# A change to a kernel

A Trainium2 kernel in raw Bass. Each change is traced through the code before it is run; then its result is given, and at the end why.

## The inputs

From the reference program:

~~~python
D_MODEL = 1024
BATCH = 1
SEQ = 512
DEPTH = 1
HEAD_DIM = 64
A_Q_HEADS = 8
A_KV_HEADS = 2
A_GROUP = A_Q_HEADS // A_KV_HEADS
B_GROUPS = ((128, 1), (512, 4), (2048, 16))
B_HEADS_PER_GROUP = 4
B_HEADS = B_HEADS_PER_GROUP * len(B_GROUPS)
GRID_W = 64
ROPE_THETA = 10000.0
Q_BLOCK = 128
N_EXPERTS = 16
EXPERT_FF = 1024
EC_CAPACITY_FACTOR = 2
NORM_EPS = 1e-6
NEG_INF = -1e30
A_Q_W = A_Q_HEADS * HEAD_DIM
A_KV_W = A_KV_HEADS * HEAD_DIM
B_W = B_HEADS * HEAD_DIM
B_OUT_W = B_HEADS_PER_GROUP * HEAD_DIM
N_IN = A_Q_W + 2 * A_KV_W + 3 * B_W + 2 * D_MODEL
kernel_name = "hybrid_gqa2drope_dilated_alibi_ecmoe"
_drawn_inputs = setup_inputs
def setup_inputs(seed: int = 0) -> dict:
    key = jax.random.key(seed)
    ks = jax.random.split(key, 16)
    f32 = jnp.float32
    nrm = lambda k, shape, fan_in: jax.random.normal(k, shape, f32) * (fan_in ** -0.5)
    gain = lambda k, shape: 1.0 + 0.02 * jax.random.normal(k, shape, f32)
    return {
        "x": jax.random.normal(ks[0], (BATCH, SEQ, D_MODEL), f32),
        "norm1_g": gain(ks[1], (DEPTH, D_MODEL)),
        "w_in": nrm(ks[2], (DEPTH, D_MODEL, N_IN), D_MODEL),
        "b_gates": 0.1 * jax.random.normal(ks[3], (DEPTH, 2 * D_MODEL), f32),
        "q_norm_g": gain(ks[4], (DEPTH, HEAD_DIM)),
        "k_norm_g": gain(ks[5], (DEPTH, HEAD_DIM)),
        "w_o_a": nrm(ks[6], (DEPTH, A_Q_W, D_MODEL), A_Q_W),
        "w_o_b": nrm(ks[7], (DEPTH, B_OUT_W, D_MODEL), B_OUT_W),
        "w_out": nrm(ks[8], (DEPTH, D_MODEL, D_MODEL), D_MODEL),
        "norm2_g": gain(ks[9], (DEPTH, D_MODEL)),
        "w_router": nrm(ks[10], (DEPTH, D_MODEL, N_EXPERTS), D_MODEL),
        "w_gate": nrm(ks[11], (DEPTH, N_EXPERTS, D_MODEL, EXPERT_FF), D_MODEL),
        "w_up": nrm(ks[12], (DEPTH, N_EXPERTS, D_MODEL, EXPERT_FF), D_MODEL),
        "w_down": nrm(ks[13], (DEPTH, N_EXPERTS, EXPERT_FF, D_MODEL), EXPERT_FF),
        "normf_g": gain(ks[14], (D_MODEL,)),
    }
def setup_inputs(seed=0):
    import zlib
    import numpy as np
    out = dict(_drawn_inputs(seed))
    spreads = {}
    factors = {'norm1_g': 7.175,
     'b_gates': 7.675,
     'q_norm_g': 8.0,
     'k_norm_g': 8.0,
     'norm2_g': 3.278,
     'normf_g': 2.876}
    for name, (base, spread) in spreads.items():
        noise = np.random.default_rng([zlib.crc32(name.encode()), seed]).standard_normal(out[name].shape)
        drawn = base * np.exp(spread * noise) if base else spread * noise
        out[name] = __import__('jax').numpy.asarray(drawn.astype(out[name].dtype))
    for name, factor in factors.items():
        out[name] = (out[name] * factor).astype(out[name].dtype)
    return out
~~~

## The kernel

This version passes the check below. Parts that the changes do not touch are left out, as marked.

~~~python
import math
from contextlib import ExitStack
import numpy as np
import concourse.bass as bass
from concourse import mybir
ALU = mybir.AluOpType
ACT = mybir.ActivationFunctionType
F32 = mybir.dt.float32
F32R = mybir.dt.float32r
AX = mybir.AxisListType.X
P = 128
SEQ = 512
D = 1024
NT = SEQ // P
KC = D // P
HD = 64
# ... lines 17 to 19 left out
B_HPG = 4
B_HEADS = NG * B_HPG
A_Q_W, A_KV_W, B_W = A_HEADS * HD, A_KV * HD, B_HEADS * HD
NE = 16
FF = 1024
CAP = 2 * SEQ // NE
# ... lines 26 to 33 left out
COL_BK = COL_BQ + B_W
COL_BV = COL_BK + B_W
COL_GA = COL_BV + B_W
COL_GB = COL_GA + D
# ... lines 38 to 43 stand in the diff
    out = [("a", i) for i in range((A_Q_W + 2 * A_KV_W) // P)]
    out += [("v", i) for i in range(B_W // P)]
    for hp in range(B_HPG // 2):
        out += [(kind, g, hp) for kind in "qk" for g in range(NG)]
    for j in range(KC):
        out += [("ga", j), ("gb", j), ("wo", j)]
    return out + [("out", i) for i in range(D // P)]
def encoder_block(nc, x, norm1_g, w_in, b_gates, q_norm_g, k_norm_g, w_o_a, w_o_b, w_out, norm2_g,
                  w_router, w_gate, w_up, w_down, normf_g, identity, rope, distance, slots, out):
    strips = strips_in_order()
    at = {s: n for n, s in enumerate(strips)}
# ... lines 55 to 60 left out
    OA, OB = A_Q_W // P, B_HPG * HD // P
    base = (nc.sbuf_base + 31) // 32 * 32
    def sb(name, shape, kib, dt=F32):
        return nc.alloc_sbuf_tensor_at(name, [P] + shape, dt, offset=base + int(kib * KIB))
    hT_hi = sb("hT_hi", [KC, SEQ], 0, F32R)
    hT_lo = sb("hT_lo", [KC, SEQ], 16, F32R)
    w_raw = sb("w_raw", [RING, KC, P], 32)
    w_hi = sb("w_hi", [RING, KC, P], 48, F32R)
    w_lo = sb("w_lo", [RING, KC, P], 64, F32R)
# ... lines 70 to 74 left out
    W0 = 111.5
# ... lines 76 to 90 left out
    q_parts = sb("q_parts", [2, A_HEADS, 2, HD], W0, F32R)
    k_parts = sb("k_parts", [2, A_KV, 3, HD], W0 + 8, F32R)
    squares = sb("squares", [D], W0 + 60)
    zA = sb("zA", [NT, A_HEADS + A_KV, HD], W0 + 60)
    qB = sb("qB", [NG, 2, SEQ], W0 + 60, F32R)
    kB = sb("kB", [2, NG, 2, SEQ], W0 + 72, F32R)
    qB_next = sb("qB_next", [2, SEQ], 105.5, F32R)
    stage_e = sb("stage_e", [2, SEQ], W0 + 60)
    m_a = sb("m_a", [SEQ], W0 + 48)
    m_b = sb("m_b", [SEQ], W0 + 50)
# ... lines 101 to 106 stand in the diff
    aff_wide = sb("aff_wide", [NT, 32], 111)
    aff = aff_wide[:, :, 0:NE]
    aff_parts = sb("aff_parts", [NT, NE, 2], 110.5, F32R)
    pos = sb("pos", [NT, NE], 109.75)
    slot_id = sb("slot_id", [CAP], 110)
    logit = sb("logit", [NT, NE], 110.25)
    w_rt = sb("w_rt", [KC, NE], 110.5)
    w_rt_wide = sb("w_rt_wide", [KC, 32], W0 + 28)
    four_parts = sb("four_parts", [2, P], W0 + 29)
    four_sum = sb("four_sum", [NE], W0 + 30)
# ... lines 117 to 127 left out
    HALF = KC // 2
# ... lines 129 to 151 left out
    g2 = small[:, 8:16]
    g2_rows = small[:, 192:200]
    bg = small[:, 16:32]
    ssq, rstd = small[:, 32:36], small[:, 36:40]
# ... lines 156 to 159 left out
    ssq_half = small[:, 184:192]
    gq, gk = sb("gq", [HD], W0 + 70), sb("gk", [HD], W0 + 70.25)
    with ExitStack() as ctx:
# ... lines 163 to 165 left out
        bank = [psum[:, i, :] for i in range(8)]
# ... lines 167 to 193 left out
        proj_done = sem("proj_done")
        proj_read_act = sem("proj_read_act")
        proj_read_dve = sem("proj_read_dve")
        dve_step = sem("dve_step")
# ... lines 198 to 210 left out
        pv_done = sem("pv_done")
# ... lines 212 to 219 left out
        m_lo_done = sem("m_lo_done")
# ... lines 221 to 240 left out
        sexp_done = sem("sexp_done")
        aff_done = sem("aff_done")
# ... lines 243 to 273 left out
        ssq3_summed = sem("ssq3_summed")
        rstd3 = sem("rstd3")
        fin_done = sem("fin_done")
        out_written = sem("out_written")
# ... lines 278 to 293 stand in the diff
        def probs_of(u):
            return (probs_a if u < NA else probs_b)[u % 3]
        def wait_probs_free(eng, u):
            before = u - 3 if u < NA else max(u - 3, NA - 1)
            if before >= 0:
# ... lines 299 to 305 stand in the diff
        PAIRS = NE // 2
        def part_at(p, matrix, h, e, k):
            return 2 * (len(HALVES) * p + HALVES.index((matrix, h, e))) + k // PART
        def parted(half):
# ... lines 310 to 318 left out
        def wait_part_used(eng, m):
            eng.wait_ge(w_slot_used[place_of(m)], turn_of(m) + 1)
        def wait_place_free(eng, m):
            if turn_of(m):
                eng.wait_ge(w_slot_used[place_of(m)], turn_of(m))
        def wait_part_in(eng, m):
# ... lines 325 to 327 left out
            eng.wait_ge(w_slot_in[place_of(m)], 16 * len(own))
# ... lines 329 to 347 left out
        def wait_sum(eng, c, f):
            if c in SUM_BANKS:
                eng.wait_ge(scattered, 8 * (PAIRS - 1) + LAST_PIECES.index((c, f)) + 1)
            else:
                eng.wait_ge(added, 8 * (PAIRS - 1) + f + 1)
        LOW_BY_POOL = [(3, 0), (2, 1), (3, 1)]
        def xin_count(p, f):
            return 2 * p + f + 2
        def wait_split(eng, n):
# ... lines 357 to 362 stand in the diff
            if kind in "av":
                eng.wait_ge(proj_done, g_at[("tok", kind, i // 2, NT - 1)] + 1)
            elif kind in "qk":
# ... lines 366 to 373 stand in the diff
        @block.sync
        def _(sp):
            def load_x(c):
                sp.dma_start(x_in[:, c, :], x_t[:, c, :]).then_inc(x_tile_in[c], 16)
            def load_strip(n):
                s = strips[n]
                if n >= RING:
                    wait_split(sp, n - RING)
                raw = w_raw[:, n % RING]
                done = w_raw_in[n % RING]
                if s[0] == "wo":
                    cols = slice(P * s[1], P * (s[1] + 1))
                    sp.dma_start(raw[:, 0:OA, :], w_oa_k[:, :, cols]).then_inc(done, 16)
                    sp.dma_start(raw[:, OA:OA + OB, :], w_ob_k[:, :, cols]).then_inc(done, 16)
# ... lines 388 to 418 left out
            for n in range(len(strips)):
                load_strip(n)
                if n == 1:
                    for c in range(1, NT):
                        load_x(c)
# ... lines 424 to 430 stand in the diff
                    sp.wait_ge(proj_done, g_at[("gate", KC - 1, 1)] + 1)
                    load_half(1)
            load_half(2)
            sp.wait_ge(m_lo_done, KC)
            load_half(3)
            wait_split(sp, len(strips) - 1)
            load_half(4)
            sp.wait_ge(proj_done, len(groups))
# ... lines 439 to 447 left out
        def _(pool):
            pool.memset(neg_half, -0.5).then_inc(neg_half_set, 1)
            pool.memset(aff_wide[:, :, NE:2 * NE], 0.0).then_inc(masks_set, 1)
            pool.wait_ge(neg_half_set, 1)
            def power(sums, into, n, width, counted, done, first):
                pool.tensor_scalar(into, sums, 1.0 / width, EPS, ALU.mult, ALU.add).then_inc(counted, 1)
                pool.wait_ge(counted, first + 1)
# ... lines 455 to 482 left out
            for i, c in enumerate(LAST_TILES):
                pool.wait_ge(ssq3, 2 * i + 2)
                pool.tensor_tensor(ssq[:, c:c + 1], ssq_half[:, 2 * c:2 * c + 1], ssq_half[:, 2 * c + 1:2 * c + 2],
                                   ALU.add).then_inc(ssq3_summed, 1)
# ... lines 487 to 489 left out
        def _(act_):
            act_.dma_start(ident[:, :], identity).then_inc(ident_in, 16)
            act_.dma_start(g1_row[0:1, :], norm1_g).then_inc(g1_in, 16)
            def square_x(c):
# ... lines 494 to 496 left out
                act_.activation(squares[:, :], x_in[:, c, :], ACT.Square,
                                accum_out=ssq[:, c:c + 1]).then_inc(sumsq_done, 1)
            def high_hT(c):
                act_.wait_ge(x_turned, c + 1)
                act_.activation(hT_hi[:, :, P * c:P * c + P], turned_two[c % 2], ACT.Copy).then_inc(hT_hi_done, 1)
# ... lines 502 to 508 stand in the diff
            square_x(0)
            split_hi(0)
            split_hi(1)
# ... lines 512 to 528 left out
            act_.dma_start(w_rt[:, :, :], w_router[0].rearrange("(k p) e -> p k e", p=P)).then_inc(router_in, 16)
            act_.dma_start(slot_id[:, :], slots).then_inc(router_in, 16)
            def read_tok(kind, p, c):
                n = g_at[("tok", kind, p, c)]
                src = bank[bank_of[n]][:, 0:2 * P]
                act_.wait_ge(proj_done, n + 1)
                if kind == "v":
                    act_.activation(vB[:, c, 2 * P * p:2 * P * (p + 1)], src, ACT.Copy)\
                        .then_inc(proj_read_act, 1)
                elif p < 2:
                    act_.activation(zA[:, c, 4 * p:4 * p + 4, :], src.rearrange("p (h d) -> p h d", d=HD),
                                    ACT.Copy).then_inc(proj_read_act, 1)
                else:
                    act_.activation(zA[:, c, 8:10, :], src[:, 0:P].rearrange("p (h d) -> p h d", d=HD), ACT.Copy)
                    act_.activation(vA[:, c, :], src[:, P:2 * P], ACT.Copy).then_inc(proj_read_act, 1)
# ... lines 544 to 574 left out
            def read_probs(u):
                head, c = divmod(u, NT)
                cols = slice(P * c, P * c + P)
                if head >= 2:
                    act_.wait_ge(pv_done, head // 2)
# ... lines 580 to 586 left out
            def read_o(i):
                act_.wait_ge(pv_done, i + 1)
                act_.activation(oT_hi[:, i, :], tp[2][:, :], ACT.Copy).then_inc(o_hi_done, 1)
            def high_col(g, hh):
                _, kind, grp, hp = col_groups[g]
                act_.wait_ge(proj_done, N_TOK + g + 1)
# ... lines 593 to 621 left out
            for hp in range(2):
                first, end = NA + 2 * NT * hp, NA + 2 * NT * (hp + 1)
# ... lines 624 to 629 left out
                for u in range(first, end + 2):
# ... lines 631 to 645 left out
                    for g in range(2) if hp else ():
                        if u == first + filled_at(B_FILL[1], g) + 2:
                            n = g_at[("gate", 0, g)]
                            act_.wait_ge(proj_done, n + 1)
                            act_.activation(stage_e[:, g, :], bank[bank_of[n]], ACT.Copy)\
                                .then_inc(proj_read_act, 1)
                            split_hi(at[("ga", 0)] + g + RING)
            act_.wait_ge(gains_in, 16 * 3)
            for b in range(2):
                act_.wait_ge(proj_read_act, N_TOK + b + 1)
                act_.activation(stage_e[:, b, :], stage_e[:, b, :], ACT.Sigmoid,
# ... lines 657 to 676 stand in the diff
                tile_summed(act_, c, p)
                if n:
# ... lines 679 to 689 stand in the diff
                    act_.wait_ge(logits_done, c - 1)
                act_.activation(h2T[:, c % 2, 0:HALF, :],
                                tp[2 * (c % 2)][:, :].rearrange("p (k i) -> p k i", i=P), ACT.Copy)\
                    .then_inc(h2T_act_done, 1)
# ... lines 694 to 713 left out
            act_.wait_ge(proj_done, len(groups))
# ... lines 715 to 721 left out
            def high_sum(c):
                act_.wait_ge(added, 8 * (PAIRS - 2) + 2 * c + 2)
                act_.activation(sum_hi[:, SUM_TILES.index(c), :], x2[:, c, :], ACT.Copy).then_inc(sum_hi_done, 1)
# ... lines 725 to 732 left out
            def sigmoid(i):
                wait_part_used(act_, part_at(i // 2, w_gate, 1, i % 2, HALF - 1))
# ... lines 735 to 742 left out
            def high_y(p, e):
                wait_part_used(act_, part_at(p, w_down, 1, e, HALF - 1))
# ... lines 745 to 770 left out
            for c in LAST_TILES:
                for f in range(2):
                    cols = slice(SEQ * f, SEQ * f + SEQ)
                    wait_sum(act_, c, f)
                    act_.activation(fin[:, c, cols], sum_of(c, f), ACT.Square,
                                    accum_out=ssq_half[:, 2 * c + f:2 * c + f + 1]).then_inc(ssq3, 1)
        @block.tensor
        def _(pe):
            def split_product(out_, k, n_k, stat, mov):
                (s_hi, s_lo), (m_hi, m_lo) = stat, mov
                pe.matmul(out_, s_hi, m_hi, start=(k == 0), stop=False)
                pe.matmul(out_, s_hi, m_lo, start=False, stop=False)
                return pe.matmul(out_, s_lo, m_hi, start=False, stop=(k == n_k - 1))
# ... lines 784 to 793 left out
            def pp_take(n):
                before = [m for m in range(n) if bank_of[m] == bank_of[n]]
                if before:
                    m = before[-1]
                    if by_act[m]:
# ... lines 799 to 805 stand in the diff
                    wait_split(pe, n0 + 1)
                    pp_take(n)
# ... lines 808 to 815 stand in the diff
                    mm.then_inc(proj_done, 1)
            def tok_group(group, n0, act_parts):
                tok_steps(group, n0, act_parts, 0, KC)
            def col_steps(group, n0, k0, k1):
                n = g_at[group]
                if k0 == 0:
                    wait_split(pe, n0)
                    pp_take(n)
                for k in range(k0, k1):
                    mm = split_product(bank[bank_of[n]], k, KC, [w[:, n0 % RING, k, :] for w in (w_hi, w_lo)],
                                       [t[:, k, :] for t in (hT_hi, hT_lo)])
                if k1 == KC:
                    mm.then_inc(proj_done, 1)
# ... lines 829 to 846 left out
            def first_group(c):
# ... lines 848 to 863 left out
                for k in range(KC):
                    mm = pe.matmul(into, hT_lo[:, k, cols], w_hi[:, s:s + 2, k, :], start=False, stop=(k == KC - 1))
                mm.then_inc(proj_done, 1)
# ... lines 867 to 870 left out
            for f in range(2):
                mm = pe.matmul(bank[2 + f][:, :], ones[0:1, :], g1_row[0:1, SEQ * f:SEQ * f + SEQ],
                               start=True, stop=True)
            mm.then_inc(g1_spread, 1)
# ... lines 875 to 891 left out
            def scores_a(u):
# ... lines 893 to 895 left out
                for v in range(2):
                    mm = pe.matmul(pp[u % 3][:, :], qA[:, h, P * c:P * c + P],
                                   kA[:, h // (A_HEADS // A_KV), v, :], start=(v == 0), stop=(v == 1))
                mm.then_inc(score_done, 1)
            def scores_b(u):
# ... lines 901 to 904 left out
                for g in range(NG):
                    dst = scores_two[u % 2][:, 0:SEQ] if g == 0 else \
                        scores_two[u % 2][:, SEQ + P * (g - 1):SEQ + P * g]
                    for v in range(2):
                        keys = kB[:, head % 2, g, v, :] if g == 0 else kB[:, head % 2, g, v, cols]
                        mm = pe.matmul(dst, q_of(head // 2, head % 2, g)[:, cols], keys, start=(v == 0), stop=(v == 1))
# ... lines 911 to 924 left out
            def values_a(i):
# ... lines 926 to 929 left out
                for k in range(NT):
                    for hh in range(2):
                        mm = pe.matmul(tp[2][HD * hh:HD * hh + HD, :], vA[:, k, HD * kv:HD * kv + HD],
                                       pT[:, hh, k, :], start=(k == 0), stop=(k == NT - 1))
                mm.then_inc(pv_done, 1)
            def values_b(hp):
# ... lines 936 to 942 left out
                for g in range(1, NG):
                    for c in range(NT):
                        for hh in range(2):
                            v0 = HD * (g * B_HPG + 2 * hp + hh)
                            cols = slice(P * c, P * c + P)
                            mm = pe.matmul(tp[2][HD * hh:HD * hh + HD, cols], vB[:, c, v0:v0 + HD],
                                           pT_dil[:, hh, g - 1, cols], start=False, stop=(g == NG - 1),
                                           skip_group_check=True)
                mm.then_inc(pv_done, 1)
# ... lines 952 to 964 left out
            pe.wait_ge(proj_read_dve, 2 * NG)
            for hp in range(2):
                todo = [(g, at[g[1:]]) for g in col_groups[N_COL_A:N_COL_A + 1]] if hp == 0 else \
                    [(("gate", 0, 0), at[("ga", 0)]), (("gate", 0, 1), at[("gb", 0)])]
                first, end = NA + 2 * NT * hp, NA + 2 * NT * (hp + 1)
                first_behind = (col_groups[N_COL_A + 1], at[col_groups[N_COL_A + 1][1:]])
                scores_b(first)
                if hp == 0:
                    values_a(OA - 1)
                    pe.wait_ge(proj_read_dve, N_COL_A)
                scores_b(first + 1)
                for u in range(first, end):
                    if u + 2 < end:
                        scores_b(u + 2)
                    if u == first:
                        pe.wait_ge(o_lo_done, OA + hp)
# ... lines 981 to 992 left out
                if hp == 0:
                    for g in col_groups[3 * NG:]:
                        col_group(g, at[g[1:]])
                    pe.wait_ge(proj_read_dve, 2 * NG + 2)
                    values_b(0)
                    pe.wait_ge(proj_read_dve, 4 * NG)
                else:
                    col_steps(("gate", 1, 0), at[("ga", 1)], KC // 2, KC)
                    pe.wait_ge(proj_read_act, N_TOK + 2)
                    values_b(1)
                    col_group(("gate", 1, 1), at[("gb", 1)])
            for j in range(KC):
# ... lines 1005 to 1007 left out
                n0 = at[("wo", j)]
                wait_split(pe, n0)
                if j == 0:
                    pe.wait_ge(o_lo_done, OA + OB)
                if j >= 2:
                    pe.wait_ge(gates_used, 2 * (j - 1))
                for b, (k0, k1) in enumerate(((0, OA), (OA, OA + OB))):
                    for k in range(k0, k1):
                        mm = split_product(tp[2 * (j % 2) + b][:, :], k - k0, k1 - k0,
# ... lines 1017 to 1023 stand in the diff
                    pe.wait_ge(h2T_dve_done, c - 1)
                for k in range(k0, k1):
                    t = pe.transpose(tp[2 * (c % 2) + k // HALF][:, P * (k % HALF):P * (k % HALF) + P],
                                     x2[:, c, P * k:P * k + P], ident[:, :])
                t.then_inc(x2_turned, 1)
            def route(c, k0=0, k1=KC):
                pe.wait_ge(h2T_act_done, c + 1)
                pe.wait_ge(h2T_dve_done, c + 1 + (k0 > 0))
                if c >= 2:
                    pe.wait_ge(smax_done, c - 1)
                for k in range(k0, k1):
                    mm = pe.matmul(bank[logit_bank[c]][:, 0:NE], h2T[:, c % 2, k, :], w_rt[:, k, :],
                                   start=(k == 0), stop=(k == KC - 1))
                if k1 == KC:
                    mm.then_inc(logits_done, 1)
            def route_two():
# ... lines 1040 to 1042 left out
                for k in range(KC):
                    j = k % 4
                    mm = pe.matmul(bank[logit_bank[1]][32 * j:32 * j + 32, P:3 * P], w_rt_wide[:, k, :],
                                   h2T[:, 0:2, k, :], start=(k < 4), stop=(k >= 4))
                mm.then_inc(four_parts_done, 1)
            def add_four(c):
                pe.wait_ge(four_parts_read, 1)
                pe.wait_ge(four_sum_set, 1)
                pe.matmul(bank[logit_bank[c]][:, 0:NE], four_parts[:, c, :], four_sum[:, :], start=True, stop=True)\
                    .then_inc(logits_done, 1)
# ... lines 1053 to 1083 stand in the diff
            keep_clock(2)
            route(3, KC - 2, KC)
            keep_clock(8)
            pe.wait_ge(aff_done, NT)
# ... lines 1088 to 1093 left out
            pe.transpose(bank[2][:, 0:NE], least_row[0:NE, :], ident[0:NE, 0:NE]).then_inc(route_turned, 1)
# ... lines 1095 to 1102 left out
            def gather_slots(p, into):
# ... lines 1104 to 1108 left out
                for c in range(NT):
                    mm = pe.matmul(into[:, 0:4], pick[:, c, :, :], aff_parts[:, c, 2 * p:2 * p + 2, :],
                                   start=(c == 0), stop=(c == NT - 1))
                mm.then_inc(slots_gathered, 1)
            def gather_first(c, n):
                cols = slice(2 * P * n, 2 * P * n + 2 * P)
                for part in (xn_hi, xn_lo):
                    mm = pe.matmul(bank[6 + n][:, 0:2 * P], pick[:, c, :, :], part[:, c, cols],
                                   start=(c == 0 and part is xn_hi), stop=(c == NT - 1 and part is xn_lo))
                if c == NT - 1:
                    mm.then_inc(gathered, 1)
# ... lines 1120 to 1125 left out
            def gather(p, f):
# ... lines 1127 to 1132 left out
                for c in range(NT):
                    for part in (xn_hi, xn_lo):
                        mm = pe.matmul(bank[6 + f][:, :], pick[:, c, :, :], part[:, c, cols],
                                       start=(c == 0 and part is xn_hi), stop=(c == NT - 1 and part is xn_lo))
                mm.then_inc(gathered, 1)
# ... lines 1138 to 1148 left out
            def gate_up(p, e, between):
                for h in range(2):
# ... lines 1151 to 1158 left out
                    for n, w in enumerate((w_gate, w_up)):
                        for k in range(HALF):
# ... lines 1161 to 1165 left out
                            for f in range(2):
                                mm = pe.matmul(bank[2 * e + n][CAP * f:CAP * f + CAP, :],
# ... lines 1168 to 1173 left out
            def turn_act(i):
                pe.wait_ge(act_done, i + 1)
                for k in range(NT):
                    part = act[:, i % 2, :].rearrange("p (i k) -> p k i", k=NT)[:, k, :]
                    t = pe.transpose(bank[2 * (i % 2)][:, P * k:P * k + P], part, ident[:, :])
                t.then_inc(act_turned, 1)
            def down(p, e, between):
# ... lines 1181 to 1187 left out
                for h in range(2):
                    for k in range(HALF):
# ... lines 1190 to 1192 left out
                        for f in range(2):
                            mm = pe.matmul(bank[4 + e][CAP * f:CAP * f + CAP, :],
# ... lines 1195 to 1200 left out
            def scatter(p, c):
                if c == 0:
                    pe.wait_ge(give_done, p + 1)
                for f in range(2):
# ... lines 1205 to 1211 left out
                    for part in (y_hi, y_lo):
                        mm = pe.matmul(bank[6 + f][:, :], give[:, p % 2, P * c:P * c + P],
# ... lines 1214 to 1225 left out
            def between_gates(p):
                def first(step):
# ... lines 1228 to 1293 left out
            for n, (c, f) in enumerate(LAST_PIECES):
                pe.wait_ge(y_lo_done, 4 * (PAIRS - 1) + 2 + f + 1)
                into = sum_of(c, f) if c in SUM_BANKS else bank[4 + f]
                for part in (y_hi, y_lo):
                    mm = pe.matmul(into[:, :], give[:, (PAIRS - 1) % 2, P * c:P * c + P],
# ... lines 1299 to 1302 left out
        def _(dve):
            steps = [0]
            def settle(ins):
                ins.then_inc(dve_step, 1)
                steps[0] += 1
                dve.wait_ge(dve_step, steps[0])
# ... lines 1309 to 1319 left out
            def split_lo(n):
                dve.wait_ge(w_hi_done, n + 1)
                raw, hi, lo = parts_of(n)
                dve.tensor_tensor(lo, raw, hi.bitcast(F32), ALU.subtract).then_inc(w_split, 1)
# ... lines 1324 to 1390 left out
            def norm_probs(u, width):
# ... lines 1392 to 1394 left out
                dve.tensor_scalar(p, p, column(rinv, u), None, ALU.mult).then_inc(probs_normed, 1)
# ... lines 1396 to 1399 left out
            def low_col(g, hh):
                _, kind, grp, hp = col_groups[g]
# ... lines 1402 to 1413 left out
                if hh:
                    last.then_inc(proj_read_dve, 1)
# ... lines 1416 to 1435 left out
            for hp in range(2):
                first, end = NA + 2 * NT * hp, NA + 2 * NT * (hp + 1)
# ... lines 1438 to 1443 left out
                for u in range(first, end + 2):
# ... lines 1445 to 1455 left out
                    if hp == 0:
# ... lines 1457 to 1460 left out
                        if u in (NA + 4, NA + 5, NA + 6):
                            split_lo(at[col_groups[u - NA][1:]] + RING)
                        if u == filled + 4:
                            split_lo(at[col_groups[N_COL_A][1:]] + RING)
                    for g in range(2) if hp else ():
                        if u == first + filled_at(B_FILL[1], g) + 3:
# ... lines 1467 to 1473 stand in the diff
                else:
                    dve.wait_ge(first_gates_open, 2)
                dve.wait_ge(branch_done, 2 * (j + 1))
                if j:
                    dve.wait_ge(m_hi_done, j)
                    dve.wait_ge(m_lo_done, j)
                for b, m in enumerate((m_a, m_b)):
                    dve.tensor_tensor(m[:, :], stage_e[:, b, :], tp[2 * (j % 2) + b][:, :], ALU.mult)\
                        .then_inc(gates_used, 1)
                dve.wait_ge(gates_used, 2 * (j + 1))
                dve.tensor_tensor(m_a[:, :], m_a[:, :], m_b[:, :], ALU.add).then_inc(merged, 1)
                if j < KC - 1:
                    split_lo(at[("wo", j)] + RING)
# ... lines 1487 to 1500 stand in the diff
                    dve.wait_ge(logits_done, c - 1)
                dve.tensor_copy(h2T[:, c % 2, k0:k1, :],
                                tp[2 * (c % 2) + 1][:, P * (k0 - HALF):P * (k1 - HALF)]
                                .rearrange("p (k i) -> p k i", i=P)).then_inc(h2T_dve_done, 1)
            def route_max(c):
                dve.wait_ge(logits_done, c + 1)
                settle(dve.tensor_reduce(smax[:, c:c + 1], bank[logit_bank[c]][:, 0:NE], AX, ALU.max, negate=True))
                dve.wait_ge(rstd2, c + 1)
                dve.tensor_scalar(logit[:, c, :], bank[logit_bank[c]][:, 0:NE], smax[:, c:c + 1], rstd[:, c:c + 1],
                                  ALU.add, ALU.mult).then_inc(smax_done, 1)
            def route_norm(c):
                dve.wait_ge(sexp_done, c + 1)
                settle(dve.reciprocal(sinv[:, c:c + 1], ssum[:, c:c + 1]))
                dve.tensor_scalar(aff[:, c, :], logit[:, c, :], sinv[:, c:c + 1], None, ALU.mult)\
                    .then_inc(aff_done, 1)
            def low_xn(c, h):
                dve.wait_ge(xn_hi_done, c + 1)
                cols = slice(SEQ * h, SEQ * h + SEQ)
                dve.scalar_tensor_tensor(xn_lo[:, c, cols].rearrange("p (k i) -> p k i", k=HALF),
                                         x2[:, c, cols].rearrange("p (i k) -> p k i", k=HALF), rstd[:, c:c + 1],
                                         xn_hi[:, c, cols].rearrange("p (k i) -> p k i", k=HALF).bitcast(F32),
# ... lines 1522 to 1558 stand in the diff
            route_norm(3)
            dve.wait_ge(masks_set, 5)
            dve.tensor_tensor_scan(later[:, 1:P], ident[:, 0:P - 1], ident[:, 0:P - 1], 0.0, ALU.add, ALU.max)\
                .then_inc(later_done, 1)
            dve.wait_ge(route_turned, 1)
            lanes = slice(0, LANES)
# ... lines 1565 to 1575 left out
            dve.tensor_copy(least_row[0:NE, :], least[0:NE, :].to_broadcast([NE, P])).then_inc(least_done, 1)
# ... lines 1577 to 1583 left out
            dve.tensor_tensor_scan(flat[2], flat[0], flat[1], 0.0, ALU.mult, ALU.add).then_inc(within_done, 1)
# ... lines 1585 to 1594 left out
            def make_pick(p, tiles=range(NT)):
                part = slice(tiles[0], tiles[-1] + 1)
# ... lines 1597 to 1601 left out
                dve.tensor_tensor(pick[:, part, :, :], place, own, ALU.is_equal).then_inc(pick_done, 1)
# ... lines 1603 to 1624 left out
            def activate(i):
                a = act[:, i % 2, :]
                dve.wait_ge(sig_done, i + 1)
                dve.tensor_tensor(a, a, bank[2 * (i % 2)][:, :], ALU.mult).then_inc(silu_half, 1)
                dve.wait_ge(silu_half, i + 1)
                wait_part_used(dve, part_at(i // 2, w_up, 1, i % 2, HALF - 1))
                if i % 2 == 0:
                    dve.wait_ge(slot_aff_done, 4 * (i // 2 + 1))
                dve.scalar_tensor_tensor(a, a, slot_aff[:, i // 2 % 2, i % 2:i % 2 + 1], bank[2 * (i % 2) + 1][:, :],
                                         ALU.mult, ALU.mult).then_inc(act_done, 1)
# ... lines 1635 to 1640 left out
            def add(p, tiles=range(NT)):
                for n in range(2 * tiles[0], 2 * tiles[-1] + 2):
                    c, f = divmod(n, 2)
                    dve.wait_ge(scattered, 8 * p + n + 1)
                    part = x2[:, c, SEQ * f:SEQ * f + SEQ]
# ... lines 1646 to 1675 left out
            for f in range(2):
                part = x2[:, 2, SEQ * f:SEQ * f + SEQ]
# ... lines 1678 to 1728 left out
~~~

## The check

Each version is built for the chip and then run in the instruction-level simulator with its race detector on. The run must end, and the outputs must be finite and agree with the reference within bounds. A version can fail by a data race, a semaphore race, a deadlock, NaN or inf, wrong values, a read of memory that it has not written, or a refusal by the build. The simulator fills memory that was never written with NaN and refuses most reads of bytes that still belong to an earlier tile. The race detector takes semaphore waits and drains, with what follows from them, as order. Queue order serves between TensorE's matmuls and transposes, except in the row-tile case below; on another engine it does not order a compute instruction's write after an earlier compute instruction's read, whatever the distance. It also counts as data races, when nothing orders them, two engines on one PSUM bank and 32-partition quadrant, reads included; two matmuls from different row tiles of one tiling mode into one bank and quadrant; and two Pool instructions in which different Q7 cores both read or both write the same 16 partitions, the cores being counted from each operand's start partition. A wait on an engine's compute instruction covers its earlier compute instructions. Most reads of SBUF or PSUM bytes last written under another tensor's name are refused, padding included.

## Change 1, to the kernel above

~~~diff
--- before.py
+++ after.py
@@ -38,6 +38,7 @@
 RING = 4
 SLOTS = 16
 FIRST_PARTED, LAST_PARTED = range(8, 14), range(92, 96)
+HALF_OUT = D // P // 2
 SCALE = HD ** -0.5
 SLOPES = [2.0 ** (-8.0 * (i + 1) / B_HEADS) for i in range(B_HEADS)]
 def strips_in_order():
@@ -101,6 +102,8 @@
     mT_hi = sb("mT_hi", [KC, SEQ], W0 + 64, F32R)
     mT_lo = sb("mT_lo", [KC, SEQ], W0 + 80, F32R)
     x2 = sb("x2", [NT, D], 80)
+    out_hi = sb("out_hi", [HALF_OUT, KC, P], W0, F32R)
+    out_lo = sb("out_lo", [HALF_OUT, KC, P], W0 + 16, F32R)
     squares2 = sb("squares2", [D], 105.5)
     h2T = sb("h2T", [2, KC, P], 96)
     LANES = 32 + NE
@@ -278,16 +281,14 @@
         groups = [("tok", kind, p, c) for kind in "av" for p in range(3) for c in range(NT)]
         groups += [("col",) + s for s in strips if s[0] in "qk"]
         groups += [("gate", j, b) for j in range(KC) for b in range(2)]
-        groups += [("res", p, c) for p in (0, 1) for c in range(NT)]
-        groups += [("res", p, c) for p, c in ((2, 0), (2, 1), (3, 0), (3, 1), (2, 2), (3, 2), (2, 3), (3, 3))]
+        groups += [("res", p, c) for p in (0, 1) for c in range(NT)] + [("res", 2, NT - 1)]
         g_at = {g: n for n, g in enumerate(groups)}
         bank_of = [n % 4 for n, g in enumerate(groups) if g[0] == "tok"]
         bank_of += [3, 5, 3, 5, 3, 5, 3] + [6, 0, 1, 2, 3] + [6, 6] + [i % 4 for i in range(2 * KC - 2)]
-        bank_of += [i % 4 for i in range(2 * NT)] + [i % 2 for i in range(2 * NT)]
+        bank_of += [i % 4 for i in range(NT)] + [i % 2 for i in range(NT + 1)]
         logit_bank = (2, 3, 2, 3)
         by_act = [g[0] in ("tok", "gate") for g in groups]
         NA = A_HEADS * NT
-        N_RES = D // P // 2 * NT
         RES0 = g_at[("res", 0, 0)]
         N_COL = 2 * NG * 2
         N_TOK = 6 * NT
@@ -299,7 +300,13 @@
                 eng.wait_ge(probs_turned, before + 1)
         def column(of, u):
             return of[:, u % 4:u % 4 + 1]
-        def tile_summed(eng, c, p=3):
+        def res_part(p, c):
+            if p < 2 and (p, c) != (1, NT - 1):
+                return HALF_OUT * p, HALF_OUT
+            return HALF_OUT + 2 * (p - 1), 2
+        def tile_summed(eng, c, p=None):
+            if p is None:
+                p = 2 if c == NT - 1 else 1
             eng.wait_ge(proj_read_dve, N_COL + g_at[("res", p, c)] - RES0 + 1)
         HALVES = [(w, h, e) for e in range(2) for h in range(2) for w in (w_gate, w_up)]
         HALVES += [(w_down, h, e) for e in range(2) for h in range(2)]
@@ -357,6 +364,8 @@
             eng.wait_ge(w_split, n + 1)
         def parts_of(n):
             k = OA + OB if strips[n][0] == "wo" else KC
+            if strips[n][0] == "out" and strips[n][1] < HALF_OUT:
+                return [w_raw[:, n % RING]] + [w[:, strips[n][1]] for w in (out_hi, out_lo)]
             return [w[:, n % RING, 0:k, :] for w in (w_raw, w_hi, w_lo)]
         def wait_used(eng, n):
             kind, i = strips[n][0:2]
@@ -366,8 +375,6 @@
                 eng.wait_ge(proj_done, g_at[("col",) + strips[n]] + 1)
             elif kind == "wo":
                 eng.wait_ge(branch_done, 2 * (i + 1))
-            elif kind == "out":
-                eng.wait_ge(proj_done, g_at[("res", i // 2, NT - 1)] + 1)
             else:
                 eng.wait_ge(proj_done, g_at[("gate", i, int(kind == "gb"))] + 1)
         block = ctx.enter_context(nc.Block())
@@ -424,7 +431,7 @@
                 if strips[n] == ("wo", 2):
                     sp.wait_ge(pv_done, OA + OB)
                     load_half(0)
-                if strips[n] == ("out", 5):
+                if strips[n] == ("out", D // P - 1):
                     sp.wait_ge(branch_done, 2 * KC)
                     for c in range(NT):
                         sp.dma_start(x2[:, c, :], x_t[:, c, :]).then_inc(x_again_in[c], 16)
@@ -502,7 +509,11 @@
             def split_hi(n):
                 arrived = sum(2 if t[0] == "wo" else 1 for t in strips[n % RING:n + 1:RING])
                 act_.wait_ge(w_raw_in[n % RING], 16 * arrived)
-                if n >= RING:
+                if n >= len(strips) - HALF_OUT:
+                    wait_used(act_, n - 2 * RING)
+                elif n >= len(strips) - 2 * HALF_OUT:
+                    act_.wait_ge(pv_done, OA + OB)
+                elif n >= RING:
                     wait_used(act_, n - RING)
                 raw, hi, _ = parts_of(n)
                 act_.activation(hi, raw, ACT.Copy).then_inc(w_hi_done, 1)
@@ -657,20 +668,22 @@
                                 bias=bg[:, KC * b:KC * b + 1]).then_inc(first_gates_open, 1)
             read_o(OA + 1)
             for j in range(KC):
+                if j == KC - 1:
+                    for n in range(at[("out", 1)], at[("out", HALF_OUT)]):
+                        split_hi(n)
                 for b in range(2) if j else ():
                     n = g_at[("gate", j, b)]
                     act_.wait_ge(proj_done, n + 1)
                     act_.wait_ge(gates_used, 2 * j)
                     act_.activation(stage_e[:, b, :], bank[bank_of[n]], ACT.Sigmoid,
                                     bias=bg[:, KC * b + j:KC * b + j + 1]).then_inc(proj_read_act, 1)
-                if j:
+                if 0 < j < KC - 1:
                     split_hi(at[("ga", j)] + RING)
                     split_hi(at[("gb", j)] + RING)
                 if j < KC - 1:
                     split_hi(at[("wo", j)] + RING)
                 act_.wait_ge(merged, j + 1)
                 act_.activation(mT_hi[:, j, :], m_a[:, :], ACT.Copy).then_inc(m_hi_done, 1)
-            split_hi(at[("wo", KC - 1)] + RING)
             for n in range(len(strips) - RING, len(strips)):
                 split_hi(n)
             def square_x2(n, c, p, cols, into):
@@ -679,11 +692,11 @@
                     act_.wait_ge(sumsq2, n)
                 act_.activation(squares2[:, cols], x2[:, c, cols], ACT.Square, accum_out=into).then_inc(sumsq2, 1)
             def square_tile(c):
-                square_x2(c, c, 3, slice(0, D), ssq[:, c:c + 1])
+                square_x2(c, c, None, slice(0, D), ssq[:, c:c + 1])
             def square_most(c):
-                square_x2(c, c, 2, slice(0, D - 2 * P), ssq[:, c:c + 1])
+                square_x2(c, c, 1, slice(0, D - 2 * P), ssq[:, c:c + 1])
             def square_rest(c):
-                square_x2(c + 1, c, 3, slice(D - 2 * P, D), ssq_half[:, 0:1])
+                square_x2(c + 1, c, None, slice(D - 2 * P, D), ssq_half[:, 0:1])
             def read_h2(c):
                 act_.wait_ge(x2_turned, c + 1)
                 if c >= 2:
@@ -799,7 +812,22 @@
                         pe.wait_ge(proj_read_act, sum(by_act[:m + 1]))
                     else:
                         pe.wait_ge(proj_read_dve, m + 1 - sum(by_act[:m + 1]))
-            def tok_steps(group, n0, act_parts, k0, k1, parts_done=None):
+            def res_steps(p, c, k0, k1, parts_done=None):
+                n, (first, width) = g_at[("res", p, c)], res_part(p, c)
+                if k0 == 0:
+                    wait_split(pe, at[("out", first + width - 1)])
+                    pp_take(n)
+                parts = (out_hi, out_lo) if p == 0 else (w_hi, w_lo)
+                some = slice(first % HALF_OUT, first % HALF_OUT + width)
+                cols = slice(P * c, P * c + P)
+                for k in range(k0, k1):
+                    if parts_done is not None:
+                        pe.wait_ge(parts_done, k + 1)
+                    mm = split_product(bank[bank_of[n]][:, 0:width * P], k, KC, [t[:, k, cols] for t in (mT_hi, mT_lo)],
+                                       [w[:, some, k, :] for w in parts])
+                if k1 == KC:
+                    mm.then_inc(proj_done, 1)
+            def tok_steps(group, n0, act_parts, k0, k1):
                 n, c = g_at[group], group[-1]
                 if k0 == 0:
                     wait_split(pe, n0)
@@ -808,8 +836,6 @@
                 s = n0 % RING
                 cols = slice(P * c, P * c + P)
                 for k in range(k0, k1):
-                    if parts_done is not None:
-                        pe.wait_ge(parts_done, k + 1)
                     mm = split_product(bank[bank_of[n]][:, 0:2 * P], k, KC, [t[:, k, cols] for t in act_parts],
                                        [w[:, s:s + 2, k, :] for w in (w_hi, w_lo)])
                 if k1 == KC:
@@ -1017,7 +1043,7 @@
                                            [w[:, n0 % RING, k, :] for w in (w_hi, w_lo)],
                                            [t[:, k, :] for t in (oT_hi, oT_lo)])
                     mm.then_inc(branch_done, 1)
-            def turn_x2(c, p=3, k0=0, k1=KC):
+            def turn_x2(c, p=None, k0=0, k1=KC):
                 tile_summed(pe, c, p)
                 if c >= 2 and k0 == 0:
                     pe.wait_ge(h2T_act_done, c - 1)
@@ -1053,31 +1079,29 @@
             def turn_aff(j):
                 two = aff_wide[:, 2 * j:2 * j + 2, :].rearrange("p c e -> p (c e)")[:, 0:LANES]
                 return pe.transpose(bank[0][0:LANES, P * j:P * j + P], two, ident[:, :])
-            def project_steps(p, c, k0, k1):
-                tok_steps(("res", p, c), at[("out", 2 * p)], (mT_hi, mT_lo), k0, k1)
-            def project(p, c):
-                tok_group(("res", p, c), at[("out", 2 * p)], (mT_hi, mT_lo))
             for k0, k1 in ((0, KC - 1), (KC - 1, KC)):
-                for group in groups[RES0:RES0 + 2]:
-                    tok_steps(group, at[("out", 0)], (mT_hi, mT_lo), k0, k1, m_lo_done)
-            for group in groups[RES0 + 2:RES0 + 12]:
-                project(*group[1:])
+                for c in range(2):
+                    res_steps(0, c, k0, k1, m_lo_done)
+            res_steps(0, 2, 0, KC)
+            res_steps(0, 3, 0, KC)
+            res_steps(1, 0, 0, KC)
+            res_steps(1, 1, 0, KC)
             pe.wait_ge(w_rt_scaled, 1)
             turn_x2(0)
-            project(2, 2)
+            res_steps(1, 2, 0, 3)
             turn_x2(1)
-            project_steps(3, 2, 0, HALF)
+            res_steps(1, 2, 3, 6)
             route_two()
-            project_steps(3, 2, HALF, KC)
+            res_steps(1, 2, 6, KC)
             add_four(0)
             add_four(1)
             turn_x2(2)
-            project(2, 3)
+            res_steps(1, 3, 0, KC)
             route(2)
-            turn_x2(3, 2, 0, KC - 2)
-            project(3, 3)
+            turn_x2(3, 1, 0, KC - 2)
+            res_steps(2, 3, 0, KC)
             route(3, 0, KC - 2)
-            turn_x2(3, 3, KC - 2, KC)
+            turn_x2(3, 2, KC - 2, KC)
             pe.wait_ge(masks_set, 1)
             pe.wait_ge(aff_done, 2)
             turn_aff(0)
@@ -1467,7 +1491,11 @@
                             split_lo(at[("ga", 0)] + g + RING)
             low_o(OA + 1)
             for j in range(KC):
-                if j:
+                if j == KC - 1:
+                    for n in range(at[("out", 1)], at[("out", HALF_OUT)]):
+                        split_lo(n)
+                    dve.wait_ge(proj_read_act, N_TOK + 2 * (j + 1))
+                elif j:
                     dve.wait_ge(proj_read_act, N_TOK + 2 * (j + 1))
                     split_lo(at[("ga", j)] + RING)
                     split_lo(at[("gb", j)] + RING)
@@ -1487,14 +1515,16 @@
                 dve.wait_ge(m_hi_done, j + 1)
                 dve.tensor_tensor(mT_lo[:, j, :], m_a[:, :], mT_hi[:, j, :].bitcast(F32), ALU.subtract)\
                     .then_inc(m_lo_done, 1)
-            split_lo(at[("wo", KC - 1)] + RING)
+            for n in range(len(strips) - RING, len(strips)):
+                split_lo(n)
             def add_residual(p, c):
                 n = g_at[("res", p, c)]
                 dve.wait_ge(proj_done, n + 1)
                 if p == 0:
                     dve.wait_ge(x_again_in[c], 16)
-                part = x2[:, c, 2 * P * p:2 * P * (p + 1)]
-                dve.tensor_tensor(part, part, bank[bank_of[n]][:, 0:2 * P], ALU.add).then_inc(proj_read_dve, 1)
+                first, width = res_part(p, c)
+                part = x2[:, c, P * first:P * (first + width)]
+                dve.tensor_tensor(part, part, bank[bank_of[n]][:, 0:P * width], ALU.add).then_inc(proj_read_dve, 1)
             def read_h2(c, n=None, k0=HALF, k1=KC):
                 dve.wait_ge(x2_turned, c + 1 if n is None else n)
                 if c >= 2 and k0 == HALF:
@@ -1522,37 +1552,33 @@
                                          ALU.mult, ALU.subtract).then_inc(xn_lo_done, 1)
             dve.wait_ge(router_in, 16 * 2)
             dve.wait_ge(gains_in, 16 * 3)
+            settle(dve.tensor_tensor(w_rt[:, :, :], w_rt[:, :, :], g2.unsqueeze(2).to_broadcast([P, KC, NE]),
+                                     ALU.mult))
+            for c in range(NT):
+                add_residual(0, c)
             dve.memset(w_rt_wide[:, :, NE:32], 0.0).then_inc(w_rt_gap_set, 1)
             dve.tensor_reduce(four_sum[:, :], ident[:, :].rearrange("p (j e) -> p e j", j=4)[:, 0:NE, :], AX, ALU.add)\
                 .then_inc(four_sum_set, 1)
-            settle(dve.tensor_tensor(w_rt[:, :, :], w_rt[:, :, :], g2.unsqueeze(2).to_broadcast([P, KC, NE]),
-                                     ALU.mult))
             dve.tensor_copy(w_rt_wide[:, :, 0:NE], w_rt[:, :, :]).then_inc(w_rt_scaled, 1)
-            for p in range(2):
-                for group in groups[RES0 + NT * p:RES0 + NT * p + NT]:
-                    add_residual(*group[1:])
-                split_lo(len(strips) - RING + 2 * p)
-                split_lo(len(strips) - RING + 2 * p + 1)
-            for group in groups[RES0 + 8:RES0 + 12]:
-                add_residual(*group[1:])
+            add_residual(1, 0)
+            add_residual(1, 1)
             read_h2(0)
-            add_residual(2, 2)
             read_h2(1)
+            low_xn(0, 0)
+            add_residual(1, 2)
             route_max(0)
-            add_residual(3, 2)
-            low_xn(0, 0)
+            route_max(1)
+            read_h2(2)
             low_xn(0, 1)
-            read_h2(2)
             route_norm(0)
-            route_max(1)
             low_xn(1, 0)
-            add_residual(2, 3)
+            add_residual(1, 3)
             low_xn(1, 1)
             read_h2(3, NT, HALF, KC - 2)
             route_norm(1)
             route_max(2)
             low_xn(2, 0)
-            add_residual(3, 3)
+            add_residual(2, 3)
             route_norm(2)
             read_h2(3, NT + 1, KC - 2, KC)
             route_max(3)
~~~

### Trace

1. The hunks, in order.
- `HALF_OUT = 4` is added.
- `out_hi` is placed at W0 and `out_lo` at W0+16 KiB, each [4, 8, 128] fp32r.
- Residual groups, `bank_of`, `tile_summed` and `res_part` change, and `N_RES` goes.
- `parts_of` and `wait_used` change for the "out" strips.
- The x reload moves from strip out 5 to out 7.
- `split_hi` gets two new wait arms. The ACT and DVE merge loops split out 1..3 at j = 7.
- The square helpers get new p values.
- `res_steps` replaces the residual use of `tok_steps`, and the PE tail is reordered.
- `add_residual` takes widths, and the DVE tail is reordered, router setup included.

2. Strip numbers. There are 6 a, 6 v, 12 q/k, 24 ga/gb/wo and 8 out strips, 56 in all. `at[("ga", j)]` = 24+3j, wo 7 is 47, and out 0..7 are 48..55. On ACT, j=0 splits 30 and j=1 splits 31, 32, 33. At j=6 it splits 46, 47, 48, at j=7 it splits 49, 50, 51, and 52..55 follow the loop. DVE follows the same sequence: `split_lo(at[("wo", j)] + RING)` gives 48 at j=6, then 49..51, then 52..55. Neither `w_hi_done` nor `w_split` skips or repeats a strip.

3. Is each high part written over something still read? For n=52..55 the wait is `wait_used(act_, n - 2 * RING)`, on strips 44..47. Strips 48..51 went to `out_hi`, so ring slots 0..3 last held 44 (wo 6), 45, 46 and 47. The waits come to branch_done 14, gate (7,0), gate (7,1) and branch_done 16, which are exactly the last readers. The low parts follow through `w_hi_done`. `wait_used` never sees an "out" strip now, so its dropped arm is unused.

4. The new bytes. One tensor is 4*8*128*4 = 16384 bytes, so the pair covers W0 to W0+32 KiB. `q_parts` (8 KiB) and `k_parts` (3 KiB) are attention inputs that are dead by then. `w_rt_wide` at W0+28, `four_parts` at W0+29 and `four_sum` at W0+30 lie inside `out_lo[3]`. `m_a` at W0+48, `stage_e` at W0+60 and mT at W0+64 are clear. The first write, strip 48, waits `pv_done` 6, after the last value product. The remaining tenants of this region stand in left-out lines.

5. Does the router setup destroy `out_lo[3]` while PE still reads it? `dve.memset(w_rt_wide[:, :, NE:32], 0.0)` used to come first. It now follows `add_residual(0, c)` for c=0..3, and the last of these waits proj_done for ("res", 0, 3), the final reader of `out_lo`. `four_sum` and the `w_rt_wide` copy come after it too. PE reads them behind `w_rt_scaled` and `four_sum_set`, so the overlap is ordered in both directions. The in-place scaling of `w_rt` at 110.5 lies outside `out_lo` and is settled before it is copied.

6. Residual shapes. (0,c) gives first 0 and width 4. (1,0..2) gives 4 and 4, strips 52..55, slots 0..3. (1,3) gives 4 and 2, slots 0 and 1. (2,3) gives 6 and 2, slice 2:4, strips 54 and 55. Each tile receives all 1024 columns once. Width 4 is 512 fp32, one whole bank and within the matmul limit. Every chain starts at k=0 and ends at k=7. Tiles 0 and 1 at p=0 run k 0..6 and then 7, in separate banks, so neither start clears the other's bits.

7. Banks. There are 24 tok, 12 col, 16 gate and 9 residual entries; the residuals take 0,1,2,3,0,1,0,1,0. `pp_take` for (1,0) waits on the DVE read of (0,0), (1,2) on (1,0), (1,3) on (1,1), and (2,3) on (1,2). `proj_read_dve` rises in DVE order (0,0..3), (1,0), (1,1), (1,2), (1,3), (2,3), the same as group order. Routing in banks 2 and 3 starts after `tile_summed(pe, 0)`, which covers the read of (0,3). `turn_aff` writes bank 0 after `turn_x2(3, 2, ...)`, which waits for the DVE read of (2,3). No bank is shared unordered in printed code.

8. Can the early splits deadlock? Raw strip 49 loads after split 45, 50 after 46, and 51 after 47, all issued by j=6. At j=7 ACT needs only raw arrivals and pv_done, then does the gates. DVE takes the low parts, then waits for the gates. Raw 52..55 wait for splits 48..51. The x reload, now after strip 55, waits branch_done 16, which needs splits only through 47 plus gates_used 14. DVE's 52..55 low parts precede its first residual read, but none of their waits needs that read. There is no cycle. x2's bytes keep the branch_done 16 wait.

9. Square waits. For tiles 0..2 the default p is 1, the complete tile. `square_most(3)` reads columns 0..767 after (1,3), which are the columns that (0,3) and (1,3) complete. `square_rest(3)` reads 768..1023 after (2,3). The transposes split at k=6 in the same way. `read_h2(3)` counts x2_turned 4 and 5 as before.

10. Tail order on DVE. `add_residual(1, 2)` needs PE's (1,2), whose last part follows `route_two`. That needs h2T tiles 0 and 1, and both DVE `read_h2` calls come earlier. `route_max(1)` waits logits_done 2, from `add_four(1)`, which PE issues before `turn_x2(2)`. `read_h2(2)` comes after it and meets x2_turned 3. `add_residual(1, 3)` precedes `turn_x2(3, 1, ...)`'s need. `route(2)` needs smax_done 1, already issued. `add_residual(2, 3)` unlocks x2_turned 5 and then `route_max(3)`.

11. One move is sensitive. `low_xn(0, 0)` waits `xn_hi_done` 1 and now stands before `add_residual(1, 2)` and `route_max(0)`. Formerly both counterparts came earlier. If the producer of xn_hi tile 0 first squared tile 2 or took the exponential of tile 0, a cycle would close. That order is in left-out lines. The printed part shows that xn_hi for tile 0 needs only tile 0's sum and rstd, whose inputs are ready by (1,0). The old DVE sequence also took both halves of `low_xn(0)` before `route_norm(0)`. No printed line closes a cycle.

12. The remaining names: `N_RES` is used in no printed line, and `tok_steps` loses `parts_done`, which only the residual calls passed. The first `res_steps` calls pass `m_lo_done`, and mT parts for k wait for k+1. In `parts_of` the out slices have shape [128, 8, 128], matching raw. They are fp32r written by ACT and by the DVE subtract, as the ring parts are.

13. Weighing: the printed counts, banks, strip slots and region reuse all agree. The riskiest new access is the write of `w_rt_wide` and `four_sum` over `out_lo[3]`, closed by `dve.wait_ge(proj_done, n + 1)` in `add_residual(0, 3)`. The remaining doubts are the unseen ACT order around xn_hi (a hang) and unseen tenants of W0..W0+32 (a race). The forecast is a pass.

Verdict before the run: it passes the check (chance of passing: 77 in 100).

### Result

The version passed the check. It also gave the right result on a Trainium2 chip.

## Why change 1 passed

A near version failed with a data race:

~~~text
RaceCondition: Single-core race (core 0)
WRITE(small_57) without proper synchronization with prior op READ(small_57) which is DVE instruction #391, but this WRITE is only synchronized with DVE instructions through #390.
Prior Instruction I-6695 : DVE TensorScalarPtr wait:S[dve_step]>=74 out=[dt.float32@aff_wide_95_set+32:[[128, 128], [1, 16]]] in=[dt.float32@logit_99_set+16:[[64, 128], [1, 16]], dt.float32@small_57_set+181:[[256, 128], [1, 1]]] op0=AluOpType.mult reverse0=False op1=AluOpType.bypass reverse1=False apply_transpose=False is_tensor_scalar_addr=False is_scalar_tensor_tensor=False is_tensor_tensor_scan=False negate_second_output=False  update:S[aff_done]++1
[cut]
~~~

From that version to this one:

~~~diff
--- before.py
+++ after.py
@@ -1574,5 +1574,4 @@
             low_xn(1, 0)
             add_residual(1, 3)
-            route_norm(1)
             low_xn(1, 1)
             read_h2(3, NT, HALF, KC - 2)
~~~

Rule, from the check's text and the message: outside TensorE, queue order does not order a compute instruction's write after an earlier compute instruction's read on the same engine. `route_norm(c)` settles its `reciprocal` into `sinv[:, c:c + 1]`, then a `tensor_scalar` reads that column and only increments `aff_done`; DVE never waits on that increment in printed code. So a second call for the same tile, with no wait in between that covers that read, is a race. The passing tail calls `route_norm(1)` once, after `read_h2(3, NT, HALF, KC - 2)`.

The near version had one more call, between `add_residual(1, 3)` and `low_xn(1, 1)`. The message's read, I-6695, fits that first call: `logit_99_set+16`, `aff_wide_95_set+32` and `small_57_set+181` are tile 1's, and it waits `dve_step` 74. The writer is cut from the message, but the versions differ only by the extra call, after which the later `route_norm(1)` writes that column again with its `reciprocal`; that write was ordered only through #390 while the read is #391. The repeat would also raise `aff_done` five times, so `pe.wait_ge(aff_done, NT)` could pass before tile 3 (not run).

The riskiest new reuse is separate: `w_rt_wide`, `four_parts` and `four_sum` lie in `out_lo[3]`. The memset follows `add_residual(0, 3)`, whose `dve.wait_ge(proj_done, n + 1)` covers the last product that reads `out_lo`.

The trace in hindsight. The forecast was right. Step 5 decided it, with the bank and order counts of steps 7 and 10. Step 8 is false: "gates_used 14"; at j = 7 `pe.wait_ge(gates_used, 2 * (j - 1))` asks for 12, and no cycle follows from either value. Step 11 says "The printed part shows that xn_hi for tile 0 needs only tile 0's sum and rstd", but the writer of `xn_hi` is in left-out lines, so that was a guess. Step 4 also rested on left-out tenants of W0 to W0+32. The pass settles both doubts for the simulator, and the chip run gave the right result. No step counted the `route_norm` calls or asked what orders a `sinv` write after its read.

To carry over. When a DVE tail is reordered by moving calls, count that each per-tile helper call with the same arguments is still made exactly once, since a repeat can rewrite a column before any wait covers its earlier read, and it raises its semaphore once too often. Where new weights overlie later scratch, find the wait on the last reader before the first scratch write.
